# A change to a kernel

A Trainium2 kernel in raw Bass. Each change is traced through the code before it is run; then its result is given, and at the end why.

## The inputs

From the reference program:

~~~python
D_MODEL = 1024
BATCH = 1
SEQ = 1024
DEPTH = 1
MIX_WIDTH = D_MODEL
ATTN_HEAD_DIM = 64
ATTN_WIDTH = MIX_WIDTH // 2
ATTN_HEADS = ATTN_WIDTH // ATTN_HEAD_DIM
ATTN_KV_HEADS = ATTN_HEADS // 4
ATTN_KV_WIDTH = ATTN_KV_HEADS * ATTN_HEAD_DIM
WINDOW = 128
ATTN_BLOCK = 128
HGRN_KEY_DIM = 128
HGRN_WIDTH = MIX_WIDTH - ATTN_WIDTH
HGRN_HEADS = HGRN_WIDTH // HGRN_KEY_DIM
HGRN_VAL_DIM = HGRN_WIDTH // HGRN_HEADS
HGRN_KEY_WIDTH = HGRN_HEADS * HGRN_KEY_DIM
CHUNK = 64
IN_SPLITS = (ATTN_WIDTH, ATTN_KV_WIDTH, ATTN_KV_WIDTH, HGRN_KEY_WIDTH, HGRN_KEY_WIDTH, HGRN_WIDTH, HGRN_WIDTH)
IN_COLS = sum(IN_SPLITS)
IN_OFFSETS = tuple(int(s) for s in np.cumsum(IN_SPLITS)[:-1])
D_FF = ((8 * D_MODEL) // 3 + 255) // 256 * 256
CONV_WIDTH = 3
N_MOD = 6
EPS = 1e-6
POOL_WIDTH = D_MODEL // 2
POOL_WINDOWS = (2, 4, 8, 16)
N_POOL_GROUPS = len(POOL_WINDOWS)
POOL_GROUP_DIM = POOL_WIDTH // N_POOL_GROUPS
DIFF_HEAD_DIM = 64
N_DIFF_HEADS = D_MODEL // (4 * DIFF_HEAD_DIM)
def setup_inputs(seed=0):
    out = dict(first_inputs(seed))
    for name, value in second_inputs(seed + 1).items():
        if name != "x":
            out[name + "_2"] = value
    return out
def setup_inputs(seed=0):
    import zlib
    import numpy as np
    out = dict(_drawn_inputs(seed))
    spreads = {}
    factors = {'mix_norm_g': 3.098,
     'attn_sinks': 64.0,
     'attn_out_g': 9.968,
     'hgrn_lb_logits': 6.619,
     'hgrn_out_g': 5.482,
     'ffn_norm_g': 3.048,
     'conv_b': 8.0,
     'lam_q1_2': 5.934,
     'lam_k1_2': 5.034,
     'lam_q2_2': 64.0,
     'lam_k2_2': 64.0}
    for name, (base, spread) in spreads.items():
        noise = np.random.default_rng([zlib.crc32(name.encode()), seed]).standard_normal(out[name].shape)
        drawn = base * np.exp(spread * noise) if base else spread * noise
        out[name] = jnp.asarray(drawn.astype(out[name].dtype))
    for name, factor in factors.items():
        out[name] = (out[name] * factor).astype(out[name].dtype)
    return out
~~~

## The kernel

This version passes the check below. Parts that the changes do not touch are left out, as marked.

~~~python
import numpy as np
import concourse.bass as bass
from concourse import mybir
from concourse.alu_op_type import AluOpType as ALU
F32 = mybir.dt.float32
F32R = mybir.dt.float32r
U32 = mybir.dt.uint32
ACT = mybir.ActivationFunctionType
AX = mybir.AxisListType
P = 128
D = 1024
T = 1024
KD = D // P
NB = T // P
HALF = 512
FF = 2816
# ... lines 17 to 19 left out
HEADS = 4
DH = 64
WINDOWS = (2, 4, 8, 16)
LEVELS = 7
NEG = -1e30
FAR = 1e32
F_TINY = 2.0 ** -63
SLOPE_STEP = 2.0 ** (-8.0 / HEADS)
# ... lines 28 to 37 stand in the diff
                      ("hgrn_g", 4), ("ffn_g", 8), ("cw0", FT), ("cw1", FT), ("cw2", FT), ("cb", FT), ("final_g", 8),
                      ("pool_scale", 4), ("subln", 1), ("pre_g", 8), ("post_g", 8), ("fpre_g", 8), ("fpost_g", 8)):
# ... lines 40 to 42 left out
C_IDENT, C_AMASK, C_LMASK, C_DIST = 0, 128, 384, 384 + LEVELS * 64
C_CNT = C_DIST + T
NCONST = C_CNT + 4 * 16
U_IN, U_OUT = 0, IN_TILES
# ... lines 47 to 56 left out
def build(nc, wstream, x_t, ada, cols_d, const_d, sinks_d, lams_d, pool_mix, x_spill, out, upto=99):
    base = 16512
    K = 1024
# ... lines 60 to 62 left out
    w_hi = [at(f"w_hi{s}", [P, 1024], F32R, 8 * K + 4 * K * s) for s in range(2)]
    w_lo = [at(f"w_lo{s}", [P, 1024], F32R, 16 * K + 4 * K * s) for s in range(2)]
# ... lines 65 to 70 left out
    const = small("const", NCONST)
    cols = small("cols", NCOLS)
    sinks = small("sinks", 8)
    lams = small("lams", 256)
    ones = small("ones", 1)
# ... lines 76 to 80 left out
    lb = small("lb", 4)
    one_minus_lb = small("one_minus_lb", 4)
    subln8 = small("subln8", 1)
    neg_lam = small("neg_lam", 1)
    lam_s = small("lam_s", 4)
# ... lines 86 to 91 left out
    at_max = small("at_max", 8)
    at_neg = small("at_neg", 8)
    at_es = small("at_es", 8)
    at_sum = small("at_sum", 8)
    at_rec = small("at_rec", 8)
    at_ssq = small("at_ssq", 8)
    at_rms = small("at_rms", 8)
    at_rinv = small("at_rinv", 8)
# ... lines 100 to 109 left out
    h_hi = at("h_hi", [P, KD, T], F32R, A0)
    h_lo = at("h_lo", [P, KD, T], F32R, A0 + 32 * K)
    ada_first = at("ada_first", [P, ADA_FIRST, KD, ADA_CHUNK], F32, A0)
    hb = at("hb", [P, 16, T], F32, A0)
    XW0 = A0 + 64 * K
    xw = at("xw", [P, 26, T], F32, XW0)
    x = xw[:, 0:KD, :]
    W0 = XW0 + 32 * K
    def wk(name, shape, dtype, kib):
# ... lines 119 to 126 stand in the diff
    y_acc = wk("y_acc", [P, KD, T], F32, 4)
    conv_u = wk("conv_u", [P, T], F32, 32)
# ... lines 129 to 153 left out
    ps = [nc.alloc_psum_tensor(f"ps{s}", [P, T], F32) for s in range(4)]
    ident = const[:, C_IDENT:C_IDENT + P]
    def col(name, n=0, w=1):
        return cols[:, COLS[name][0] + n:COLS[name][0] + n + w]
    def colv(name):
        return cols[:, COLS[name][0]:COLS[name][0] + COLS[name][1]].rearrange("p (n a) -> p n a", a=1)
    def half(t, h):
        return t[:, h * HALF:(h + 1) * HALF]
    def sem(name):
        return nc.alloc_semaphore(name)
    class Chain:
# ... lines 165 to 168 left out
        def step(self, ins):
            ins.then_inc(self.s, 1)
            self.n += 1
        def wait(self, back=0):
            self.eng.wait_ge(self.s, self.value() - back if back else self.value())
        def enter(self, i, per):
            self.base, self.n, self.i, self.per = self.base + self.n, 0, i, per
        def leave(self, trips):
            assert self.n == self.per, (self.n, self.per)
            self.base, self.n, self.i = self.base + self.per * trips, 0, None
# ... lines 179 to 185 stand in the diff
    ada_rest_ready, ada_rest_acc, ada_rest_sum, mod_rest = (sem("ada_rest_ready"), sem("ada_rest_acc"),
                                                            sem("ada_rest_sum"), sem("mod_rest"))
    sq_ready, sq_added, stat_ready, rms_ready, rinv_ready, rb_ready = (
# ... lines 189 to 194 stand in the diff
    hg_vs, hg_vt, hg_v, hg_kt, hg_ktok, hg_kv, hg_ss, hg_s, hg_cp, hg_o, hg_oc, hg_sq = (
        sem(n) for n in ("hg_vs", "hg_vt", "hg_v", "hg_kt", "hg_ktok", "hg_kv", "hg_ss", "hg_s", "hg_cp", "hg_o",
                         "hg_oc", "hg_sq"))
    hg_sum, hg_root, hg_on, hg_ot, hg_done = (sem(n) for n in ("hg_sum", "hg_root", "hg_on", "hg_ot", "hg_done"))
# ... lines 199 to 205 stand in the diff
    ffn = [{n: sem(f"ffn{b}_{n}") for n in ("conv0", "conv", "silu", "act", "hi", "act_ready", "dn_full",
                                            "dn_free")} for b in (1, 2)]
    fin_x = sem("fin_x")
    spilled = sem("spilled")
    pl_free, pl_w, pl_pooled, pl_mixed, pl_hi, pl_ready = (
        sem(n) for n in ("pl_free", "pl_w", "pl_pooled", "pl_mixed", "pl_hi", "pl_ready"))
# ... lines 212 to 215 left out
        sem(n) for n in ("vd_t", "vd_ready", "df_qs", "df_s", "df_m", "df_ex", "df_a", "df_t", "df_atr",
                         "df_pv", "df_oc"))
# ... lines 218 to 221 left out
        sem(n) for n in ("o2_free", "x_back2", "post_scaled", "post_added"))
    lam_ready, lam_exp = sem("lam_ready"), sem("lam_exp")
    lam_loaded, sinks_loaded = sem("lam_loaded"), sem("sinks_loaded")
# ... lines 225 to 230 left out
    def _(sp):
        def load_unit(u, s, first=False):
            if not first:
                sp.wait_ge(w_split, 2 * u - 2)
# ... lines 235 to 247 stand in the diff
                load_unit(2 * i + s, s)
            load_ada(i)
        with sp.Fori(ADA_REST, UPTO.get(upto, UNITS) // 2) as i:
            for s in range(2):
                load_unit(2 * i + s, s)
    @block.gpsimd
# ... lines 254 to 259 stand in the diff
            if not first:
                pool.wait_ge(unit_done, u - 1)
            pool.tensor_tensor(w_hi[s][:, :], raw[s][:, :], ones[:, :].broadcast_to([P, 1024]),
                               ALU.mult).then_inc(w_split, 1)
# ... lines 264 to 272 left out
    def _(pe):
        def unit_tile(ps_out, s, nk, off, hi, lo, first_k=0, start=True, stop=True):
            for k in range(nk):
# ... lines 276 to 281 left out
                for h in range(2):
                    sl = slice(h * HALF, (h + 1) * HALF)
                    mm = pe.matmul(ps_out[:, sl], w_lo[s][:, wsl], hi[:, first_k + k, sl], start=False, stop=z)
            return mm
        def gemm_pair(i, u0, hi, lo, free):
            for s in range(2):
                pe.wait_ge(w_split, 2 * (2 * i + (u0 + s)) + 2)
# ... lines 289 to 301 stand in the diff
        def branch(u0, hi, lo, full, free):
            with pe.Fori(0, 2) as i:
                for s in range(2):
                    pe.wait_ge(w_split, 2 * (2 * i + (u0 + s)) + 2)
# ... lines 306 to 308 left out
        def norm(n):
            pe.wait_ge(sq_added, KD * (n + 1))
            for j in range(NB):
                mm = pe.matmul(ps[3][:, j:j + 1], sq_sum[:, j * P:(j + 1) * P], ones[:, :], start=True, stop=True)
            mm.then_inc(stat_ready, 1)
            pe.wait_ge(rinv_ready, n + 1)
            for j in range(NB):
                mm = pe.matmul(ps[2][:, j * P:(j + 1) * P], rinv[:, j:j + 1].broadcast_to([P, P]), ident,
                               start=True, stop=True)
            mm.then_inc(rb_ready, 1)
        def transposes(dst, src, n=NB):
            for j in range(n):
# ... lines 321 to 347 stand in the diff
            pe.wait_ge(hg_vs, h + 1)
            pe.wait_ge(hg_sq, h + 1)
# ... lines 350 to 384 left out
        for h in range(HEADS):
            pe.wait_ge(hg_on, h + 1)
            pe.wait_ge(hg_done, h - 1) if h >= 2 else None
# ... lines 388 to 442 stand in the diff
        first_pair(U_OUT, h_hi, h_lo, mixed_ready, 0)
        gemm(KD, U_OUT, h_hi, h_lo, out_free, first=1)
# ... lines 445 to 479 left out
        gemm(4, U_POOL, h_hi, h_lo, pl_free, first=1)
# ... lines 481 to 497 left out
        def diff_scores(h, i):
# ... lines 499 to 502 left out
            for c in range(2):
                rows = slice(DH * c, DH * (c + 1))
                for k0 in range(0, nk, HALF):
                    k1 = min(nk, k0 + HALF)
                    mm = pe.matmul(ps[c][:, k0:k1], df_q[rows, i % 2, :], df_k[rows, k0:k1], start=True, stop=True)
# ... lines 508 to 523 stand in the diff
            gate_half(h, 0)
# ... lines 525 to 547 left out
        first_pair(U_OUT2, h_hi, h_lo, mx_ready, 0, dst=(ps[2], ps[3]))
        gemm(KD, U_OUT2, h_hi, h_lo, o2_free, first=1)
# ... lines 550 to 556 left out
    def _(act):
        chain = Chain(act, act_chain)
        def norm(n, src, ready):
            for k in range(KD):
                ready(k)
                if k >= 2:
                    act.wait_ge(sq_added, KD * n + k - 1)
                act.activation(sq[k % 2][:, :], src[:, k, :], ACT.Square).then_inc(sq_ready, 1)
            act.wait_ge(stat_ready, n + 1)
            act.activation(rms[:, :], ps[3][:, 0:NB], ACT.Sqrt, bias=eps[:, :], scale=1.0 / D).then_inc(rms_ready, 1)
        def norm_split(m, shift=None):
            for k in range(KD):
# ... lines 569 to 601 stand in the diff
        k_e, k_tok, q_e, v_tok, v_stage = (hb[:, n, :] for n in (6, 7, 8, 9, 13))
        act.sem_inc(hg_sq, 1)
        with act.Fori(0, HEADS) as h:
            act.activation(v_stage, xw[:, T_I + h, :], ACT.Copy).then_inc(hg_vs, 1)
# ... lines 606 to 621 left out
            act.activation(d_s[0], ps[0][:, :], ACT.Square).then_inc(hg_oc, 1)
            act.activation(xw[:, T_I + h, :], ps[0][:, :], ACT.Copy).then_inc(hg_sq, 1)
        act.wait_ge(hg_sum, HEADS)
# ... lines 625 to 654 stand in the diff
        act.wait_ge(at_out, HEADS)
        act.dma_start(x, x_t).then_inc(x_back, 16)
        for k in range(KD):
            act.activation(h_hi[:, k, :], xw[:, T_G + k, :], ACT.Copy).then_inc(mixed_hi, 1)
# ... lines 659 to 713 left out
        for base_t, sc, dst in ((0, DH ** -0.5, qo), (4, 1.0, df_kv[:, :, 0, :]), (8, 1.0, vt)):
# ... lines 715 to 781 left out
    def _(dve):
        chain = Chain(dve, dve_chain)
# ... lines 784 to 790 left out
        def norm(n, added=KD - 1):
            for k in range(added, KD):
                add_square(n, k)
            dve.wait_ge(rms_ready, n + 1)
            dve.reciprocal(rinv[:, :], rms[:, :]).then_inc(rinv_ready, 1)
            dve.wait_ge(rb_ready, n + 1)
        def norm_split(m, src, gain, shift=None):
# ... lines 798 to 805 left out
            for k in range(KD):
                if k >= 2:
                    low(k - 2)
                    dve.wait_ge(h_ready, KD * m + k - 1)
                dve.scalar_tensor_tensor(sq[k % 2][:, :], src[:, k, :], gain(k), ps[2][:, :], ALU.mult,
# ... lines 811 to 829 stand in the diff
                for hh in range(2):
                    sl = slice(hh * w, (hh + 1) * w)
                    if k == 0:
                        ins = dve.tensor_scalar(dst[:, sl], src[:, k, sl], cond[:, 0:1], None, ALU.mult)
                    else:
                        chain.wait(1)
                        ins = dve.scalar_tensor_tensor(dst[:, sl], src[:, k, sl], cond[:, k:k + 1], dst[:, sl],
                                                       ALU.mult, ALU.add)
                    if inc is not None and k == KD - 1 and hh == 1:
# ... lines 839 to 873 stand in the diff
        chain.step(dve.memset(resets.rearrange("p (c t) -> p c t", c=NB)[:, :, 0:1], 0.0))
        chain.wait()
        dve.wait_ge(hg_act, 1)
        for h in range(HEADS):
            dve.tensor_scalar(xw[:, T_F + h, :], xw[:, T_F + h, :], one_minus_lb[:, h:h + 1], lb[:, h:h + 1],
# ... lines 879 to 884 stand in the diff
        lmask = const[:, C_LMASK:C_LMASK + LEVELS * 64].bitcast(U32).rearrange("p (l t) -> p l t", l=LEVELS)
        def copy_scores(h, lv):
            dve.wait_ge(const_ready, 16)
# ... lines 888 to 966 left out
        hg_gate(2)
# ... lines 968 to 1028 stand in the diff
            dve.wait_ge(mixed_hi, k + 1)
            dve.tensor_tensor(h_lo[:, k, :], xw[:, T_G + k, :], h_hi[:, k, :].bitcast(F32),
                              ALU.subtract).then_inc(mixed_ready, 1)
# ... lines 1032 to 1133 left out
        bias = const[:, C_DIST:C_DIST + T]
# ... lines 1135 to 1174 left out
        for first, gate in ((0, gate_a), (HEADS // 2, gate_b_tile)):
# ... lines 1176 to 1229 left out
        norm(4, added=0)
        dve.wait_ge(x_back2, 16)
        post(0, y2, "post_g", post_t, squares=5)
        norm(5, added=KD - 2)
# ... lines 1234 to 1261 left out
def up_units(w):
    k, n = w.shape
    return w.reshape(k // P, P, n // P, P).transpose(2, 1, 0, 3).reshape(n // P, P, k)
# ... lines 1265 to 1267 left out
def ffn_units(first, second, down):
    a, b = up_units(first), up_units(second)
    d = down.reshape(FG, 2, P, 2, 4, P).transpose(0, 3, 2, 4, 1, 5).reshape(FT, P, D)
    order = [a[0], b[0], a[1], b[1]]
    for i in range(1, FG):
        order += [a[2 * i], b[2 * i], d[2 * i - 2], d[2 * i - 1], a[2 * i + 1], b[2 * i + 1]]
    return np.stack(order + [d[FT - 2], d[FT - 1]])
def kernel(**inputs):
# ... lines 1276 to 1278 left out
    heads = np.arange(D // 2).reshape(2, HEADS, DH).transpose(1, 0, 2).reshape(-1)
    w_in, b_in = v["w_in"][0], v["b_in"][0]
# ... lines 1281 to 1291 stand in the diff
    assert wstream.shape == (UNITS, P, D)
    cw = v["conv_w"][0]
# ... lines 1294 to 1319 left out
~~~

## The check

Each version is built for the chip and then run in the instruction-level simulator with its race detector on. The run must end, and the outputs must be finite and agree with the reference within bounds. A version can fail by a data race, a semaphore race, a deadlock, NaN or inf, wrong values, a read of memory that it has not written, or a refusal by the build. The simulator fills memory that was never written with NaN and refuses most reads of bytes that still belong to an earlier tile. The race detector takes semaphore waits and drains, with what follows from them, as order. Queue order serves between TensorE's matmuls and transposes, except in the row-tile case below; on another engine it does not order a compute instruction's write after an earlier compute instruction's read, whatever the distance. It also counts as data races, when nothing orders them, two engines on one PSUM bank and 32-partition quadrant, reads included; two matmuls from different row tiles of one tiling mode into one bank and quadrant; and two Pool instructions in which different Q7 cores both read or both write the same 16 partitions, the cores being counted from each operand's start partition. A wait on an engine's compute instruction covers its earlier compute instructions. Most reads of SBUF or PSUM bytes last written under another tensor's name are refused, padding included.

## Change 1, to the kernel above

~~~diff
--- before.py
+++ after.py
@@ -28,10 +28,12 @@
 LAMBDA_INIT = 0.2
 T_F, T_Q, T_I, T_G, T_QA, T_KA, T_VA = 0, 4, 8, 12, 16, 20, 21
 IN_TILES = 22
+ATTN_UNITS = 6
 M_SHIFT, M_SCALE, M_GATE, M_SHIFT_F, M_SCALE_F, M_GATE_F = (8 * n for n in range(6))
 ADA_CHUNK = 512
 ADA_FIRST = 4
 ADA_REST = 8
+ADA_BLOCKS = ADA_REST - 3
 COLS = {}
 _n = 0
 for _name, _width in (("c", 8), ("ada_b", 48), ("mix_g", 8), ("b_in", 22), ("attn_g", 4), ("lb0", 4), ("lb1", 4),
@@ -119,8 +121,13 @@
         return at(name, shape, dtype, W0 + int(kib * K))
     def xk(name, shape, dtype, kib):
         return at(name, shape, dtype, XW0 + int(kib * K))
-    ada_rest = wk("ada_rest", [P, KD, ADA_CHUNK], F32, 56)
-    ada_acc = wk("ada_acc", [P, ADA_CHUNK], F32, 72)
+    ada_rest = xk("ada_rest", [P, KD, ADA_CHUNK], F32, 4 * T_G)
+    at_p = [xk(f"at_p{j}", [P, T], F32, 88 + 4 * j) for j in range(2)]
+    at_pt_s = [xk("at_pt0", [P, T], F32, 96), xw[:, T_VA, :]]
+    va_tok = xk("va_tok", [P, NB, P], F32, 100)
+    at_qs = xk("at_qs", [P, HALF], F32, 104)
+    at_ks = xk("at_ks", [P, 256], F32, 106)
+    at_scr = xk("at_scr", [P, NB, HALF], F32, 88)
     ada_acc4 = wk("ada_acc4", [P, ADA_FIRST, ADA_CHUNK], F32, 4)
     sq = [wk(f"sq{s}", [P, T], F32, 64 + 4 * s) for s in range(2)]
     sq_sum = wk("sq_sum", [P, T], F32, 0)
@@ -179,7 +186,8 @@
     raw_ready = [sem(f"raw_ready{s}") for s in range(2)]
     w_split = sem("w_split")
     unit_done = sem("unit_done")
-    cols_ready, const_ready, x_ready = sem("cols_ready"), sem("const_ready"), sem("x_ready")
+    cols_ready, const_ready = sem("cols_ready"), sem("const_ready")
+    x_ready = [sem(f"x_ready{j}") for j in range(2)]
     ada_first_ready = [sem(f"ada_first_ready{j}") for j in range(ADA_FIRST)]
     cond_ready, ones_ready, eps_ready = sem("cond_ready"), sem("ones_ready"), sem("eps_ready")
     ada_first_acc, ada_first_sum, mod_first = sem("ada_first_acc"), sem("ada_first_sum"), sem("mod_first")
@@ -189,6 +197,7 @@
         sem("sq_ready"), sem("sq_added"), sem("stat_ready"), sem("rms_ready"), sem("rinv_ready"), sem("rb_ready"))
     nrm_scaled, nrm_hi, h_ready = sem("nrm_scaled"), sem("nrm_hi"), sem("h_ready")
     in_free = sem("in_free")
+    fill_full, fill_used = sem("fill_full"), sem("fill_used")
     f_ready, g_ready, hg_act = sem("f_ready"), sem("g_ready"), sem("hg_act")
     hg_zero, hg_k, hg_b, hg_d, hg_qe, hg_e, hg_qem, hg_kem, hg_p = (
         sem(n) for n in ("hg_zero", "hg_k", "hg_b", "hg_d", "hg_qe", "hg_e", "hg_qem", "hg_kem", "hg_p"))
@@ -199,7 +208,7 @@
     va_t, va_ready = sem("va_t"), sem("va_ready")
     at_q, at_s, at_m, at_e, at_t, at_pt, at_o, at_done = (
         sem(n) for n in ("at_q", "at_s", "at_m", "at_e", "at_t", "at_pt", "at_o", "at_done"))
-    at_sumsq, at_root, at_on, at_ot, at_out = (sem(n) for n in ("at_sumsq", "at_root", "at_on", "at_ot", "at_out"))
+    at_root, at_inv, at_on, at_ot, at_out = (sem(n) for n in ("at_root", "at_inv", "at_on", "at_ot", "at_out"))
     mixed_hi, mixed_ready = sem("mixed_hi"), sem("mixed_ready")
     x_back = sem("x_back")
     out_free = sem("out_free")
@@ -235,13 +244,15 @@
             sp.dma_start(raw[s][:, :], wstream[u, :, :]).then_inc(raw_ready[s], 16)
         def load_ada(j, first=False):
             if not first:
-                sp.wait_ge(ada_rest_acc, j)
+                sp.wait_ge(ada_rest_sum, j)
             sp.dma_start(ada_rest[:, :, :], ada[ADA_FIRST + j, :, :, :]).then_inc(ada_rest_ready, 16)
         sp.dma_start(cols[:, :], cols_d).then_inc(cols_ready, 16)
-        sp.dma_start(x, x_t).then_inc(x_ready, 16)
-        for s in range(2):
-            load_unit(s, s, first=True)
-        sp.wait_ge(h_ready, KD)
+        for j in range(2):
+            sp.dma_start(x[:, 4 * j:4 * j + 4, :], x_t[:, 4 * j:4 * j + 4, :]).then_inc(x_ready[j], 16)
+        for j in range(ADA_FIRST):
+            sp.dma_start(ada_first[:, j, :, :], ada[j, :, :, :]).then_inc(ada_first_ready[j], 16)
+            if j % 2:
+                load_unit(j // 2, j // 2, first=True)
         load_ada(0, first=True)
         with sp.Fori(1, ADA_REST) as i:
             for s in range(2):
@@ -254,6 +265,13 @@
     def _(pool):
         pool.memset(ones[:, :], 1.0).then_inc(ones_ready, 1)
         pool.memset(eps[:, :], EPS).then_inc(eps_ready, 1)
+        for k in range(KD):
+            pool.wait_ge(sq_ready, k + 1)
+            if k == 0:
+                pool.tensor_copy(sq_sum[:, :], sq[0][:, :]).then_inc(sq_added, 1)
+            else:
+                pool.wait_ge(sq_added, k)
+                pool.tensor_tensor(sq_sum[:, :], sq_sum[:, :], sq[k % 2][:, :], ALU.add).then_inc(sq_added, 1)
         pool.wait_ge(ones_ready, 1)
         def split(u, s, i, first=False):
             pool.wait_ge(raw_ready[s], 16 * i + 16)
@@ -289,13 +307,27 @@
                 pe.wait_ge(free, 2 * i + (s + 1))
                 unit_tile(ps[s], s, KD, 0, hi, lo).then_inc(unit_done, 1)
         def first_pair(u0, hi, lo, ready, count, dst=(ps[0], ps[1])):
-            pe.wait_ge(w_split, 2 * u0 + 4)
-            for k in range(KD):
-                pe.wait_ge(ready, count + k + 1)
-                for s in range(2):
+            lead = 2
+            pe.wait_ge(w_split, 2 * u0 + 2)
+            for n in range(KD + lead):
+                for s, k in ((0, n), (1, n - lead)):
+                    if not 0 <= k < KD:
+                        continue
+                    if s == 0:
+                        pe.wait_ge(ready, count + k + 1)
+                    elif k == 0:
+                        pe.wait_ge(w_split, 2 * u0 + 4)
                     mm = unit_tile(dst[s], s, 1, k * P, hi, lo, first_k=k, start=(k == 0), stop=(k == KD - 1))
                     if k == KD - 1:
                         mm.then_inc(unit_done, 1)
+        def unit_half(dst, s, hf, hi, lo):
+            sl = slice(hf * HALF, (hf + 1) * HALF)
+            for k in range(KD):
+                wsl = slice(k * P, (k + 1) * P)
+                pe.matmul(dst, w_hi[s][:, wsl], hi[:, k, sl], start=(k == 0), stop=False)
+                pe.matmul(dst, w_hi[s][:, wsl], lo[:, k, sl], start=False, stop=False)
+                mm = pe.matmul(dst, w_lo[s][:, wsl], hi[:, k, sl], start=False, stop=(k == KD - 1))
+            return mm
         def gemm(units, u0, hi, lo, free, first=0):
             with pe.Fori(first, units // 2) as i:
                 gemm_pair(i, u0, hi, lo, free)
@@ -321,27 +353,89 @@
                 mm = pe.transpose(dst[:, j * P:(j + 1) * P], src[:, j * P:(j + 1) * P], ident)
             return mm
         pe.wait_ge(ones_ready, 1)
+        pe.wait_ge(const_ready, 16)
+        norm(0)
         pe.wait_ge(ada_first_acc, 1)
         for j in range(16):
             mm = pe.matmul(ps[3][:, 16 + j:17 + j], ada_acc4[:, j // 4, (j % 4) * P:(j % 4 + 1) * P], ones[:, :],
                            start=True, stop=True)
         mm.then_inc(ada_first_sum, 1)
-        pe.wait_ge(const_ready, 16)
-        norm(0)
+        def ada_chunk(j):
+            pe.wait_ge(ada_rest_acc, j + 1)
+            for n in range(4):
+                mm = pe.matmul(ps[3][:, HALF + n:HALF + n + 1], ada_rest[:, 0, n * P:(n + 1) * P], ones[:, :],
+                               start=True, stop=True)
+            mm.then_inc(ada_rest_sum, 1)
         pe.wait_ge(mod_first, 1)
         first_pair(U_IN, h_hi, h_lo, h_ready, 0)
-        with pe.Fori(1, ADA_REST + 1) as i:
+        ada_chunk(0)
+        with pe.Fori(1, ATTN_UNITS // 2) as i:
             gemm_pair(i, U_IN, h_hi, h_lo, in_free)
-            pe.wait_ge(ada_rest_acc, i)
-            for j in range(4):
-                mm = pe.matmul(ps[3][:, j:j + 1], ada_acc[:, j * P:(j + 1) * P], ones[:, :], start=True, stop=True)
-            mm.then_inc(ada_rest_sum, 1)
-        with pe.Fori(ADA_REST + 1, IN_TILES // 2) as i:
-            gemm_pair(i, U_IN, h_hi, h_lo, in_free)
+            ada_chunk(i)
+        pe.wait_ge(in_free, 2 + 1)
+        transposes(ps[2], xw[:, T_VA, :]).then_inc(va_t, 1)
+        def fill(n, f):
+            if f % 2 == 0:
+                pe.wait_ge(w_split, 4 * n + (2 * (U_IN + ATTN_UNITS + f // 2) + 2))
+            pe.wait_ge(fill_used, 4 * n + (f + 1))
+            mm = unit_half(half(ps[3], 1), f // 2, f % 2, h_hi, h_lo)
+            mm.then_inc(unit_done if f % 2 else fill_full, 1)
+        def window(n, first=False, with_ada=False):
+            kcs = (1,) if first else (0, 1)
+            def turn(j):
+                pe.wait_ge(at_e, 2 * n + (j + 1))
+                pe.wait_ge(at_pt, 2 * n + (j + 1))
+                for kc in kcs:
+                    for g in range(HEADS):
+                        mm = pe.transpose(ps[2][:, (kc * HEADS + g) * P:(kc * HEADS + g + 1) * P],
+                                          at_p[j][:, g * 256 + kc * P:g * 256 + (kc + 1) * P], ident)
+                mm.then_inc(at_t, 1)
+            def values(j):
+                pe.wait_ge(at_pt, 2 * n + (j + 2))
+                if not first:
+                    pe.wait_ge(at_done, 2 * n + (j - 1))
+                for g in range(HEADS):
+                    for kc in kcs:
+                        rhs = (va_tok[:, 0, DH * j:DH * (j + 1)] if first
+                               else va_tok[:, n + (kc - 1), DH * j:DH * (j + 1)])
+                        mm = pe.matmul(ps[3][:, j * 256 + g * DH:j * 256 + (g + 1) * DH],
+                                       at_pt_s[j][:, (kc * HEADS + g) * P:(kc * HEADS + g + 1) * P], rhs,
+                                       start=(kc == kcs[0]), stop=(kc == 1))
+                mm.then_inc(at_o, 1)
+            pe.wait_ge(at_q, n + 1)
+            for j in range(2):
+                rows = slice(DH * j, DH * (j + 1))
+                for g in range(HEADS):
+                    if first:
+                        mm = pe.matmul(ps[j][:, g * 256 + P:(g + 1) * 256], at_qs[rows, g * P:(g + 1) * P],
+                                       xw[rows, T_KA, 0:P], start=True, stop=True)
+                    else:
+                        mm = pe.matmul(ps[j][:, g * 256:(g + 1) * 256], at_qs[rows, g * P:(g + 1) * P],
+                                       at_ks[rows, :], start=True, stop=True)
+                mm.then_inc(at_s, 1)
+            if with_ada:
+                pe.wait_ge(mod_rest, n + 3)
+            fill(n, 0)
+            fill(n, 1)
+            turn(0)
+            fill(n, 2)
+            values(0)
+            turn(1)
+            fill(n, 3)
+            values(1)
+            if with_ada:
+                pe.wait_ge(fill_used, 4 * n + 5)
+                ada_chunk(n + 3)
+        window(0, first=True, with_ada=True)
+        with pe.Fori(1, ADA_BLOCKS) as n:
+            window(n, with_ada=True)
+        pe.wait_ge(mod_rest, ADA_REST)
+        with pe.Fori(ADA_BLOCKS, NB) as n:
+            window(n)
         if upto < 2:
             return
-        pe.wait_ge(in_free, IN_TILES + 2)
-        pe.wait_ge(mod_rest, ADA_REST)
+        pe.wait_ge(at_done, 2 * NB)
+        pe.wait_ge(fill_used, 4 * NB + 1)
         k_f, b_c, d_s, p_s = hb[:, 0, :], hb[:, 1, :], (hb[:, 2, :], hb[:, 3, :]), (hb[:, 4, :], hb[:, 5, :])
         k_e, k_tok, q_e, v_tok, s_t, state, v_stage = (hb[:, n, :] for n in (6, 7, 8, 9, 10, 11, 13))
         with pe.Fori(0, HEADS) as h:
@@ -388,55 +482,11 @@
             transposes(ps[h % 2], hb[:, h % 2, :]).then_inc(hg_ot, 1)
         if upto < 3:
             return
-        pe.wait_ge(hg_done, HEADS)
-        transposes(ps[0], xw[:, T_VA, :]).then_inc(va_t, 1)
-        pe.wait_ge(va_ready, 1)
-        q_s, k_s, p_t = hb[:, 4, 0:HALF], hb[:, 4, HALF:HALF + 256], [hb[:, 7 + j, :] for j in range(2)]
-        at_p = [hb[:, 5 + j, :] for j in range(2)]
-        va_tok = hb[:, 3, :].rearrange("p (n f) -> p n f", n=NB)
-        def window(n, first=False):
-            kcs = (1,) if first else (0, 1)
-            pe.wait_ge(at_q, n + 1)
-            pe.wait_ge(va_ready, 1)
-            for j in range(2):
-                for g in range(HEADS):
-                    rows = slice(DH * j, DH * (j + 1))
-                    if first:
-                        mm = pe.matmul(ps[j][:, g * 256 + P:(g + 1) * 256], q_s[rows, g * P:(g + 1) * P],
-                                       xw[rows, T_KA, 0:P], start=True, stop=True)
-                    else:
-                        mm = pe.matmul(ps[j][:, g * 256:(g + 1) * 256], q_s[rows, g * P:(g + 1) * P],
-                                       k_s[rows, :], start=True, stop=True)
-                mm.then_inc(at_s, 1)
-            for j in range(2):
-                pe.wait_ge(at_e, 2 * n + (j + 1))
-                if not (first and j == 0):
-                    pe.wait_ge(at_pt, 2 * n + j)
-                for kc in kcs:
-                    for g in range(HEADS):
-                        mm = pe.transpose(ps[2][:, (kc * HEADS + g) * P:(kc * HEADS + g + 1) * P],
-                                          at_p[j][:, g * 256 + kc * P:g * 256 + (kc + 1) * P], ident)
-                mm.then_inc(at_t, 1)
-                pe.wait_ge(at_pt, 2 * n + (j + 1))
-                if not first:
-                    pe.wait_ge(at_done, 2 * n + (j - 1))
-                for g in range(HEADS):
-                    for kc in kcs:
-                        rhs = (va_tok[:, 0, DH * j:DH * (j + 1)] if first
-                               else va_tok[:, n + (kc - 1), DH * j:DH * (j + 1)])
-                        mm = pe.matmul(ps[3][:, j * HALF + g * DH:j * HALF + (g + 1) * DH],
-                                       p_t[j][:, (kc * HEADS + g) * P:(kc * HEADS + g + 1) * P], rhs,
-                                       start=(kc == kcs[0]), stop=(kc == 1))
-                mm.then_inc(at_o, 1)
-        window(0, first=True)
-        with pe.Fori(1, NB) as n:
-            window(n)
-        at_oall = hb[:, 9:13, :].rearrange("p a n -> p (a n)").rearrange("p (n g f) -> p n g f", n=NB, g=HEADS)
         pe.wait_ge(at_on, 1)
         for g in range(HEADS):
             pe.wait_ge(at_out, g - 1) if g >= 2 else None
             for n in range(NB):
-                mm = pe.transpose(ps[g % 2][:, n * P:(n + 1) * P], at_oall[:, n, g, :], ident)
+                mm = pe.transpose(ps[2 + g % 2][:, n * P:(n + 1) * P], xw[:, T_QA + g, n * P:(n + 1) * P], ident)
             mm.then_inc(at_ot, 1)
         if upto < 4:
             return
@@ -508,16 +558,10 @@
             mm.then_inc(df_s, 1)
         def gate_half(h, i):
             s, hf = i // 2 % 2, i % 2
-            sl = slice(hf * HALF, (hf + 1) * HALF)
-            dst = half(ps[3], 1)
             if hf == 0:
                 pe.wait_ge(w_split, 8 * h + (2 * (U_GATE + i // 2) + 2))
             pe.wait_ge(gate_tanh, NB * h + (i + 1))
-            for k in range(KD):
-                wsl = slice(k * P, (k + 1) * P)
-                pe.matmul(dst, w_hi[s][:, wsl], h_hi[:, k, sl], start=(k == 0), stop=False)
-                pe.matmul(dst, w_hi[s][:, wsl], h_lo[:, k, sl], start=False, stop=False)
-                mm = pe.matmul(dst, w_lo[s][:, wsl], h_hi[:, k, sl], start=False, stop=(k == KD - 1))
+            mm = unit_half(half(ps[3], 1), s, hf, h_hi, h_lo)
             mm.then_inc(unit_done if hf else gate_full, 1)
         with pe.Fori(0, HEADS) as h:
             diff_scores(h, 0)
@@ -569,33 +613,73 @@
                 act.wait_ge(nrm_scaled, KD * m + k + 1)
                 act.activation(h_hi[:, k, :], sq[k % 2][:, :], ACT.Identity,
                                bias=(mod[:, shift + k:shift + k + 1] if shift is not None else 0.0)).then_inc(nrm_hi, 1)
-        for j in range(ADA_FIRST):
-            act.dma_start(ada_first[:, j, :, :], ada[j, :, :, :]).then_inc(ada_first_ready[j], 16)
         act.dma_start(const[:, :], const_d).then_inc(const_ready, 16)
         act.dma_start(sinks[:, :], sinks_d.partition_broadcast(P)).then_inc(sinks_loaded, 16)
         act.dma_start(lams[:, :], lams_d.partition_broadcast(P)).then_inc(lam_loaded, 16)
         act.wait_ge(cols_ready, 16)
         act.activation(cond[:, :], col("c", 0, 8), ACT.Silu).then_inc(cond_ready, 1)
+        act.wait_ge(eps_ready, 1)
+        norm(0, x, lambda k: act.wait_ge(x_ready[k // 4], 16))
+        act.wait_ge(mod_first, 1)
+        norm_split(0, M_SHIFT)
+        act.sem_inc(in_free, 2)
+        for s, t in enumerate((T_VA, T_KA)):
+            act.wait_ge(unit_done, U_IN + s + 1)
+            act.activation(xw[:, t, :], ps[s][:, :], ACT.Identity, bias=col("b_in", t)).then_inc(in_free, 1)
+        with act.Fori(1, ATTN_UNITS // 2) as i:
+            for s in range(2):
+                act.wait_ge(unit_done, 2 * i + (U_IN + s + 1))
+                act.wait_ge(cols_ready, 16)
+                act.activation(xw[:, 2 * i + (T_QA + s - 2), :], ps[s][:, :], ACT.Identity,
+                               bias=colv("b_in")[:, 2 * i + (T_QA + s - 2), :]).then_inc(in_free, 1)
         act.wait_ge(lam_ready, 1)
         act.activation(lb[:, :], one_minus_lb[:, :], ACT.Sigmoid).then_inc(lam_exp, 1)
         act.activation(lam_s[:, 2:4], lam_s[:, 0:2], ACT.Exp).then_inc(lam_exp, 1)
-        act.wait_ge(eps_ready, 1)
-        norm(0, x, lambda k: act.wait_ge(x_ready, 16))
-        act.wait_ge(mod_first, 1)
-        norm_split(0, M_SHIFT)
-        act.sem_inc(in_free, 2)
-        with act.Fori(0, IN_TILES // 2) as i:
-            for s in range(2):
-                act.wait_ge(unit_done, 2 * i + (U_IN + s + 1))
+        act.wait_ge(va_t, 1)
+        act.activation(va_tok[:, :, :], ps[2][:, :].rearrange("p (n f) -> p n f", n=NB), ACT.Copy).then_inc(at_pt, 1)
+        act.sem_inc(fill_used, 1)
+        def window(n, first=False):
+            lo = P if first else 0
+            def exps(j):
+                act.wait_ge(at_m, 2 * n + (j + 1))
+                for g in range(HEADS):
+                    part = at_p[j][:, g * 256 + lo:(g + 1) * 256]
+                    act.activation(part, part, ACT.Exp, bias=at_neg[:, 4 * j + g:4 * j + g + 1],
+                                   accum_out=at_sum[:, 4 * j + g:4 * j + g + 1])
+                act.activation(at_es[:, 4 * j:4 * j + 4], at_es[:, 4 * j:4 * j + 4], ACT.Exp).then_inc(at_e, 1)
+            def turned(j):
+                act.wait_ge(at_t, 2 * n + (j + 1))
+                act.activation(at_pt_s[j][:, 4 * lo:], ps[2][:, 4 * lo:], ACT.Copy).then_inc(at_pt, 1)
+            def filled(f):
+                s, hf = f // 2, f % 2
+                if hf:
+                    act.wait_ge(unit_done, 2 * n + (U_IN + ATTN_UNITS + s + 1))
+                else:
+                    act.wait_ge(fill_full, 2 * n + (s + 1))
                 act.wait_ge(cols_ready, 16)
-                act.activation(xw[:, 2 * i + s, :], ps[s][:, :], ACT.Identity,
-                               bias=colv("b_in")[:, 2 * i + s, :]).then_inc(in_free, 1)
-        if upto < 2:
-            return
-        act.wait_ge(in_free, IN_TILES + 2)
+                act.activation(xw[:, 2 * n + s, hf * HALF:(hf + 1) * HALF], half(ps[3], 1), ACT.Identity,
+                               bias=colv("b_in")[:, 2 * n + s, :]).then_inc(fill_used, 1)
+            exps(0)
+            filled(0)
+            exps(1)
+            filled(1)
+            turned(0)
+            filled(2)
+            turned(1)
+            filled(3)
+        window(0, first=True)
+        with act.Fori(1, ADA_BLOCKS) as n:
+            window(n)
+        act.wait_ge(fill_used, 4 * ADA_BLOCKS + 1)
         act.activation(xw[:, T_F:T_F + 4, :], xw[:, T_F:T_F + 4, :], ACT.Sigmoid).then_inc(hg_act, 1)
         act.activation(xw[:, T_Q:T_Q + 4, :], xw[:, T_Q:T_Q + 4, :], ACT.Silu).then_inc(hg_act, 1)
+        with act.Fori(ADA_BLOCKS, NB) as n:
+            window(n)
+        if upto < 2:
+            return
+        act.wait_ge(fill_used, 4 * NB + 1)
         act.activation(xw[:, T_G:T_G + 4, :], xw[:, T_G:T_G + 4, :], ACT.Silu).then_inc(hg_act, 1)
+        act.wait_ge(at_done, 2 * NB)
         act.wait_ge(f_ready, 2 * HEADS)
         act.activation(xw[:, 22:26, :], xw[:, 22:26, :], ACT.Ln).then_inc(g_ready, 1)
         b_c, d_s, p_s = hb[:, 1, :], (hb[:, 2, :], hb[:, 3, :]), (hb[:, 4, :], hb[:, 5, :])
@@ -625,30 +709,22 @@
         act.activation(hg_rms[:, :], hg_ssq[:, :], ACT.Sqrt, bias=eps[:, :], scale=1.0 / P).then_inc(hg_root, 1)
         if upto < 3:
             return
-        va_stage = hb[:, 3, :]
-        act.wait_ge(va_t, 1)
-        act.activation(va_stage, ps[0][:, :], ACT.Copy).then_inc(va_ready, 1)
-        at_p = [hb[:, 5 + j, :] for j in range(2)]
-        p_t = [hb[:, 7 + j, :] for j in range(2)]
-        def window(n, first=False):
-            lo = P if first else 0
-            for j in range(2):
-                act.wait_ge(at_m, 2 * n + (j + 1))
-                for g in range(HEADS):
-                    part = at_p[j][:, g * 256 + lo:(g + 1) * 256]
-                    act.activation(part, part, ACT.Exp, bias=at_neg[:, 4 * j + g:4 * j + g + 1],
-                                   accum_out=at_sum[:, 4 * j + g:4 * j + g + 1])
-                act.activation(at_es[:, 4 * j:4 * j + 4], at_es[:, 4 * j:4 * j + 4], ACT.Exp).then_inc(at_e, 1)
-                act.wait_ge(at_t, 2 * n + (j + 1))
-                act.activation(p_t[j][:, 4 * lo:], ps[2][:, 4 * lo:], ACT.Copy).then_inc(at_pt, 1)
-        window(0, first=True)
-        with act.Fori(1, NB) as n:
-            window(n)
-        act.wait_ge(at_sumsq, NB)
+        act.wait_ge(hg_d, 8 * HEADS)
+        act.wait_ge(at_done, 2 * NB)
+        o_blocks = xw[:, T_QA:T_QA + 4, :].rearrange("p g (n f) -> p n g f", n=NB)
+        for n in range(NB):
+            ins = act.activation(at_scr[:, n, :].rearrange("p (g f) -> p g f", g=HEADS), o_blocks[:, n, :, :], ACT.Square,
+                                 accum_out=at_ssq[:, n:n + 1])
+        ins.then_inc(at_root, 1)
+        act.wait_ge(at_root, 1)
         act.activation(at_rms[:, :], at_ssq[:, :], ACT.Sqrt, bias=eps[:, :], scale=1.0 / (4 * P)).then_inc(at_root, 1)
+        act.wait_ge(at_inv, 1)
+        for n in range(NB):
+            ins = act.activation(o_blocks[:, n, :, :], o_blocks[:, n, :, :], ACT.Copy, scale=at_rinv[:, n:n + 1])
+        ins.then_inc(at_on, 1)
         for g in range(HEADS):
             act.wait_ge(at_ot, g + 1)
-            act.activation(xw[:, T_QA + g, :], ps[g % 2][:, :], ACT.Copy, scale=col("attn_g", g)).then_inc(at_out, 1)
+            act.activation(xw[:, T_QA + g, :], ps[2 + g % 2][:, :], ACT.Copy, scale=col("attn_g", g)).then_inc(at_out, 1)
         if upto < 4:
             return
         act.wait_ge(hg_done, HEADS)
@@ -811,19 +887,6 @@
                                          ALU.mult).then_inc(nrm_scaled, 1)
             low(KD - 2)
             low(KD - 1)
-        dve.wait_ge(cols_ready, 16)
-        dve.wait_ge(lam_loaded, 16)
-        chain.step(dve.tensor_tensor(one_minus_lb[:, :], col("lb0", 0, 4), col("lb1", 0, 4), ALU.subtract))
-        chain.step(dve.tensor_tensor_reduce(lams[:, 0:64], lams[:, 0:64], lams[:, 64:128], 1.0, 0.0, ALU.mult,
-                                            ALU.add, lam_s[:, 0:1]))
-        dve.tensor_tensor_reduce(lams[:, 128:192], lams[:, 128:192], lams[:, 192:256], 1.0, 0.0, ALU.mult,
-                                 ALU.add, lam_s[:, 1:2]).then_inc(lam_ready, 1)
-        dve.wait_ge(lam_exp, 2)
-        chain.step(dve.tensor_scalar(one_minus_lb[:, :], lb[:, :], -1.0, 1.0, ALU.mult, ALU.add))
-        chain.step(dve.tensor_tensor(neg_lam[:, :], lam_s[:, 3:4], lam_s[:, 2:3], ALU.subtract))
-        chain.step(dve.tensor_scalar(subln8[:, :], col("subln"), 1.0 - LAMBDA_INIT, None, ALU.mult))
-        chain.wait()
-        chain.step(dve.tensor_scalar(neg_lam[:, :], neg_lam[:, :], -LAMBDA_INIT, None, ALU.add))
         def ada_sum(dst, src, inc=None):
             w = ADA_CHUNK // 2
             for k in range(KD):
@@ -839,35 +902,108 @@
                         ins.then_inc(inc, 1)
                     else:
                         chain.step(ins)
+        dve.wait_ge(cols_ready, 16)
         dve.wait_ge(cond_ready, 1)
         for j in range(ADA_FIRST):
             dve.wait_ge(ada_first_ready[j], 16)
             ada_sum(ada_acc4[:, j, :], ada_first[:, j, :, :], ada_first_acc if j == ADA_FIRST - 1 else None)
+            if j == ADA_FIRST - 2:
+                norm(0, added=KD)
         dve.wait_ge(ada_first_sum, 1)
         chain.step(dve.tensor_tensor(mod[:, 0:16], ps[3][:, 16:32], col("ada_b", 0, 16), ALU.add))
         chain.wait()
         dve.scalar_tensor_tensor(gain_m[:, :], mod[:, M_SCALE:M_SCALE + 8], 1.0, col("mix_g", 0, 8), ALU.add,
                                  ALU.mult).then_inc(mod_first, 1)
-        norm(0, added=0)
         dve.wait_ge(mod_first, 1)
         norm_split(0, x, lambda k: gain_m[:, k:k + 1], M_SHIFT)
+        dve.wait_ge(lam_loaded, 16)
+        chain.step(dve.tensor_tensor(one_minus_lb[:, :], col("lb0", 0, 4), col("lb1", 0, 4), ALU.subtract))
+        chain.step(dve.tensor_tensor_reduce(lams[:, 0:64], lams[:, 0:64], lams[:, 64:128], 1.0, 0.0, ALU.mult,
+                                            ALU.add, lam_s[:, 0:1]))
+        dve.tensor_tensor_reduce(lams[:, 128:192], lams[:, 128:192], lams[:, 192:256], 1.0, 0.0, ALU.mult,
+                                 ALU.add, lam_s[:, 1:2]).then_inc(lam_ready, 1)
+        dve.wait_ge(lam_exp, 2)
+        chain.step(dve.tensor_scalar(one_minus_lb[:, :], lb[:, :], -1.0, 1.0, ALU.mult, ALU.add))
+        chain.step(dve.tensor_tensor(neg_lam[:, :], lam_s[:, 3:4], lam_s[:, 2:3], ALU.subtract))
+        chain.step(dve.tensor_scalar(subln8[:, :], col("subln"), 1.0 - LAMBDA_INIT, None, ALU.mult))
+        chain.wait()
+        chain.step(dve.tensor_scalar(neg_lam[:, :], neg_lam[:, :], -LAMBDA_INIT, None, ALU.add))
         mod_v = mod[:, 16:48].rearrange("p (j n) -> p j n", n=4)
         ada_b_v = col("ada_b", 16, 32).rearrange("p (j n) -> p j n", n=4)
-        with dve.Fori(0, ADA_REST) as j:
-            chain.enter(j, 2 * KD - 1)
+        ADA_STEPS = 2 * KD - 1
+        def ada_products(j):
             dve.wait_ge(ada_rest_ready, 16 * j + 16)
-            ada_sum(ada_acc, ada_rest, ada_rest_acc)
-            chain.leave(ADA_REST)
+            ada_sum(ada_rest[:, 0, :], ada_rest, ada_rest_acc)
+        def ada_mod(j):
             dve.wait_ge(ada_rest_sum, j + 1)
-            dve.tensor_tensor(mod_v[:, j, :], ps[3][:, 0:4], ada_b_v[:, j, :], ALU.add).then_inc(mod_rest, 1)
+            dve.tensor_tensor(mod_v[:, j, :], ps[3][:, HALF:HALF + 4], ada_b_v[:, j, :], ALU.add).then_inc(mod_rest, 1)
+        ada_products(0)
+        ada_mod(0)
+        with dve.Fori(1, ATTN_UNITS // 2) as i:
+            chain.enter(i - 1, ADA_STEPS)
+            ada_products(i)
+            chain.leave(ATTN_UNITS // 2 - 1)
+            ada_mod(i)
+        k_s = at_ks[:, :]
+        q_s = at_qs[:, :].rearrange("p (g t) -> p g t", g=HEADS)
+        p_v = [at_p[j][:, :].rearrange("p (g t) -> p g t", g=HEADS) for j in range(2)]
+        o_v = xw[:, T_QA:T_QA + 4, :].rearrange("p g (n j f) -> p n g j f", n=NB, j=2)
+        amask = const[:, C_AMASK:C_AMASK + 256].rearrange("p (a t) -> p a t", a=1)
+        dve.wait_ge(sinks_loaded, 16)
+        dve.wait_ge(in_free, ATTN_UNITS + 2)
+        WIN = 10
+        def window(n, first=False, with_ada=False):
+            lo = P if first else 0
+            w = 256 - lo
+            q_in = xw[:, T_QA:T_QA + 4, 0:P] if first else xw[:, T_QA:T_QA + 4, bass.ds(n * P, P)]
+            if not first:
+                dve.tensor_copy(k_s, xw[:, T_KA, bass.ds(n * P - P, 256)])
+            dve.tensor_scalar(q_s, q_in, DH ** -0.5, None, ALU.mult).then_inc(at_q, 1)
+            for j in range(2):
+                hd = slice(4 * j, 4 * j + 4)
+                dve.wait_ge(at_s, 2 * n + (j + 1))
+                chain.step(dve.tensor_tensor(p_v[j][:, :, lo:], ps[j][:, :].rearrange("p (g t) -> p g t", g=HEADS)[:, :, lo:],
+                                             amask[:, :, lo:].broadcast_to([P, HEADS, w]), ALU.add))
+                chain.wait()
+                chain.step(dve.tensor_reduce(at_max[:, hd], p_v[j][:, :, lo:], AX.X, ALU.max))
+                chain.wait()
+                chain.step(dve.tensor_tensor(at_max[:, hd], at_max[:, hd], sinks[:, hd], ALU.max))
+                chain.wait()
+                dve.tensor_tensor(at_es[:, hd], sinks[:, hd], at_max[:, hd], ALU.subtract)
+                dve.tensor_scalar(at_neg[:, hd], at_max[:, hd], -1.0, None, ALU.mult).then_inc(at_m, 1)
+            if with_ada:
+                ada_products(n + 3)
+            for j in range(2):
+                hd = slice(4 * j, 4 * j + 4)
+                dve.wait_ge(at_e, 2 * n + (j + 1))
+                chain.step(dve.tensor_tensor(at_sum[:, hd], at_sum[:, hd], at_es[:, hd], ALU.add))
+                chain.wait()
+                chain.step(dve.reciprocal(at_rec[:, hd], at_sum[:, hd]))
+                chain.wait()
+                dve.wait_ge(at_o, 2 * n + (j + 1))
+                o_out = o_v[:, 0, :, j, :] if first else o_v[:, n, :, j, :]
+                dve.tensor_tensor(o_out, ps[3][:, j * 256:(j + 1) * 256].rearrange("p (g f) -> p g f", g=HEADS),
+                                  at_rec[:, hd].rearrange("p (g a) -> p g a", a=1).broadcast_to([P, HEADS, DH]),
+                                  ALU.mult).then_inc(at_done, 1)
+            if with_ada:
+                ada_mod(n + 3)
+        window(0, first=True, with_ada=True)
+        with dve.Fori(1, ADA_BLOCKS) as n:
+            chain.enter(n - 1, WIN + ADA_STEPS)
+            window(n, with_ada=True)
+            chain.leave(ADA_BLOCKS - 1)
         dve.wait_ge(mod_rest, ADA_REST)
         dve.scalar_tensor_tensor(gain_f[:, :], mod[:, M_SCALE_F:M_SCALE_F + 8], 1.0, col("ffn_g", 0, 8), ALU.add,
                                  ALU.mult).then_inc(mod_rest, 1)
+        with dve.Fori(ADA_BLOCKS, NB) as n:
+            chain.enter(n - ADA_BLOCKS, WIN)
+            window(n)
+            chain.leave(NB - ADA_BLOCKS)
         if upto < 2:
             return
         k_f, b_c, d_s, p_s = hb[:, 0, :], hb[:, 1, :], (hb[:, 2, :], hb[:, 3, :]), (hb[:, 4, :], hb[:, 5, :])
         k_e, q_e, s_t, state, resets = (hb[:, n, :] for n in (6, 8, 10, 11, 12))
-        dve.wait_ge(in_free, IN_TILES + 2)
+        dve.wait_ge(unit_done, IN_TILES)
         chain.step(dve.memset(resets, 1.0))
         chain.step(dve.memset(s_t, 0.0))
         chain.wait(1)
@@ -879,6 +1015,7 @@
                               ALU.mult, ALU.add).then_inc(f_ready, 1)
         for h in range(HEADS):
             dve.wait_ge(f_ready, h + 1)
+            dve.wait_ge(at_done, 2 * NB)
             dve.tensor_scalar(xw[:, 22 + h, :], xw[:, T_F + h, :], F_TINY, None, ALU.max).then_inc(f_ready, 1)
         dve.wait_ge(hg_act, 3)
         dve.wait_ge(g_ready, 1)
@@ -968,61 +1105,8 @@
         hg_gate(3)
         if upto < 3:
             return
-        k_s = hb[:, 4, HALF:HALF + 256]
-        q_s = hb[:, 4, 0:HALF].rearrange("p (g t) -> p g t", g=HEADS)
-        at_p = [hb[:, 5 + j, :].rearrange("p (g t) -> p g t", g=HEADS) for j in range(2)]
-        at_oall = hb[:, 9:13, :].rearrange("p a n -> p (a n)").rearrange("p (n g j f) -> p n g j f", n=NB, g=HEADS, j=2)
-        at_scr = hb[:, 13, 0:HALF]
-        amask = const[:, C_AMASK:C_AMASK + 256].rearrange("p (a t) -> p a t", a=1)
-        dve.wait_ge(sinks_loaded, 16)
-        WIN = 10
-        def window(n, first=False):
-            lo = P if first else 0
-            w = 256 - lo
-            q_in = xw[:, T_QA:T_QA + 4, 0:P] if first else xw[:, T_QA:T_QA + 4, bass.ds(n * P, P)]
-            if not first:
-                dve.tensor_copy(k_s, xw[:, T_KA, bass.ds(n * P - P, 256)])
-            dve.tensor_scalar(q_s, q_in, DH ** -0.5, None, ALU.mult).then_inc(at_q, 1)
-            for j in range(2):
-                hd = slice(4 * j, 4 * j + 4)
-                dve.wait_ge(at_s, 2 * n + (j + 1))
-                chain.step(dve.tensor_tensor(at_p[j][:, :, lo:], ps[j][:, :].rearrange("p (g t) -> p g t", g=HEADS)[:, :, lo:],
-                                             amask[:, :, lo:].broadcast_to([P, HEADS, w]), ALU.add))
-                chain.wait()
-                chain.step(dve.tensor_reduce(at_max[:, hd], at_p[j][:, :, lo:], AX.X, ALU.max))
-                chain.wait()
-                chain.step(dve.tensor_tensor(at_max[:, hd], at_max[:, hd], sinks[:, hd], ALU.max))
-                chain.wait()
-                dve.tensor_tensor(at_es[:, hd], sinks[:, hd], at_max[:, hd], ALU.subtract)
-                dve.tensor_scalar(at_neg[:, hd], at_max[:, hd], -1.0, None, ALU.mult).then_inc(at_m, 1)
-            for j in range(2):
-                hd = slice(4 * j, 4 * j + 4)
-                dve.wait_ge(at_e, 2 * n + (j + 1))
-                chain.step(dve.tensor_tensor(at_sum[:, hd], at_sum[:, hd], at_es[:, hd], ALU.add))
-                chain.wait()
-                chain.step(dve.reciprocal(at_rec[:, hd], at_sum[:, hd]))
-                chain.wait()
-                dve.wait_ge(at_o, 2 * n + (j + 1))
-                o_out = at_oall[:, 0, :, j, :] if first else at_oall[:, n, :, j, :]
-                dve.tensor_tensor(o_out, ps[3][:, j * HALF:j * HALF + 256].rearrange("p (g f) -> p g f", g=HEADS),
-                                  at_rec[:, hd].rearrange("p (g a) -> p g a", a=1).broadcast_to([P, HEADS, DH]),
-                                  ALU.mult).then_inc(at_done, 1)
-        window(0, first=True)
-        with dve.Fori(1, NB) as n:
-            chain.enter(n - 1, WIN)
-            window(n)
-            chain.leave(NB - 1)
-        dve.wait_ge(at_done, 2 * NB)
-        o_flat = hb[:, 9:13, :].rearrange("p a n -> p (a n)").rearrange("p (n f) -> p n f", n=NB)
-        for n in range(NB):
-            dve.tensor_tensor_reduce(at_scr, o_flat[:, n, :], o_flat[:, n, :], 1.0, 0.0, ALU.mult, ALU.add,
-                                     at_ssq[:, n:n + 1]).then_inc(at_sumsq, 1)
-            dve.wait_ge(at_sumsq, n + 1)
-        dve.wait_ge(at_root, 1)
-        chain.step(dve.reciprocal(at_rinv[:, :], at_rms[:, :]))
-        chain.wait()
-        dve.tensor_tensor(o_flat, o_flat, at_rinv[:, :].rearrange("p (n a) -> p n a", a=1).broadcast_to([P, NB, HALF]),
-                          ALU.mult).then_inc(at_on, 1)
+        dve.wait_ge(at_root, 2)
+        dve.reciprocal(at_rinv[:, :], at_rms[:, :]).then_inc(at_inv, 1)
         if upto < 4:
             return
         for k in range(KD):
@@ -1281,11 +1365,13 @@
     offs = np.cumsum([0, 512, 128, 128, 512, 512, 512, 512])
     seg = {n: np.arange(offs[i], offs[i + 1]) for i, n in enumerate(("qa", "ka", "va", "q", "f", "i", "g"))}
     order = np.concatenate([seg["f"], seg["q"], seg["i"], seg["g"], heads, seg["ka"], seg["va"]])
+    in_units = up_units(w_in[:, order])
+    in_units = np.concatenate([in_units[[T_VA, T_KA]], in_units[T_QA:T_KA], in_units[:T_QA]])
     rows_out = np.concatenate([np.arange(512, 1024), heads])
     w2 = v["w_in_2"][0]
     wu, wd = v["w_up"][0], v["w_down"][0]
     wstream = np.concatenate([
-        up_units(w_in[:, order]), up_units(v["w_out"][0][rows_out]), ffn_units(wu[:, :FF], wu[:, FF:], wd),
+        in_units, up_units(v["w_out"][0][rows_out]), ffn_units(wu[:, :FF], wu[:, FF:], wd),
         up_units(w2[:, 0:512]), branch_units(v["w_branch_a_2"][0]), up_units(w2[:, 512:2048]),
         up_units(w2[:, 2048:4096]), branch_units(v["w_branch_b_2"][0]),
         up_units(v["w_out_2"][0]), ffn_units(v["w_ffn_gate_2"][0], v["w_ffn_up_2"][0], v["w_ffn_down_2"][0])])
~~~

### Trace

1. Hunks in order.
 - ATTN_UNITS = 6, ADA_BLOCKS = 5.
 - `ada_rest` moves to XW0+48K, `ada_acc` goes. New: `at_p` 88/92K, `at_pt0` 96K, `va_tok` 100K, `at_qs` 104K, `at_ks` 106K, `at_scr` 88K; `at_pt_s[1]` is xw tile 21.
 - `x_ready` becomes two semaphores; `fill_full`, `fill_used`, `at_inv` are added.
 - SP: x in halves, `ada_first` loads, `load_ada` now waits `ada_rest_sum`.
 - Pool: adds the first norm's squares into `sq_sum`.
 - PE: `first_pair` staggered, `unit_half`, `ada_chunk` to ps[3] columns 512..515, windows with `fill` into the upper half of ps[3] and attention values at `j * 256`, final transposes to ps[2]/ps[3].
 - ACT: input evacuation, windows, at_ssq by `accum_out`.
 - DVE: order changed, windows moved forward, output into xw[T_QA].
 - Host: units for VA, KA, QA come first.

2. Early buffers. x covers XW0..32K, `sq_sum` 32..36K, `ada_acc4` 36..44K, `ada_rest` 48..64K, `sq` 96..104K. `load_ada(0, first=True)` without a wait touches none of the others. `va_tok` and `at_pt0` reuse the sq bytes only after `va_t`, behind all of `h_ready`. Each new name is written before its read: `at_qs` and `at_ks` by DVE before `at_q` (the first window reads xw for keys), `at_p` by DVE before the exp. The first window writes and reads only columns 512.. of `at_pt_s`. The end of `at_ks` is XW0+107K, against XW0+106K for the old `ada_acc`; A0 is left out, so no total can be formed.

3. Startup ordering. Pool adds k after `sq_ready` k+1 and its own `sq_added` k; ACT waits `sq_added` k-1 before reusing sq[k % 2]; PE waits 8. DVE joins `norm(0, added=KD)` after its third chunk and waits only for ACT and PE, neither of which waits for the fourth chunk before `rb_ready`. ACT's ps[3] columns 0..7 read precedes `rinv_ready`, so the PE write at 16..31 in the same bank is ordered.

4. Ada chunks. Is the in-place sum safe? `dst` is block 0 of `ada_rest`; k = 0 scales it in place, later k read other blocks, with `chain.wait(1)`. For j = 1, SP waits `ada_rest_sum` 1, after PE has read chunk 0, and PE waited `ada_rest_acc` 1. Middle: chunk 3 in window 0 needs units 6 and 7 loaded ahead of it in SP's i = 3, the same units that window's fills need. Last: chunk 7 in window 4, units 14 and 15. Tiles 12..15 are first written by ACT in windows 6 and 7, after that PE read.

5. Chain counts. A window has 2×3 + 2×2 = 10 steps, ada 15, so `WIN + ADA_STEPS` = 25 matches. Trips are 2, 4 and 3, as each `leave` says.

6. Deadlock question for window n. `fill_used` starts at 1. fill(0) waits 4n+1, fill(1) 4n+2 (ACT `filled(0)` after `exps(0)`), turn(0) waits `at_e` 2n+1 and `at_pt` 2n+1, fill(2) waits 4n+3, values(0) waits `at_pt` 2n+2, turn(1) waits `at_e` 2n+2 and `at_pt` 2n+2, fill(3) 4n+4, values(1) `at_pt` 2n+3. ACT's order is exps 0, filled 0, exps 1, filled 1, turned 0, filled 2, turned 1, filled 3. Each wait is met by work ahead of it; n = 0, 4 and 7 give the same shape. `unit_done` 2n+7 and 2n+8 fit units 6+2n and 7+2n. No cycle.

7. Upper bank of ps[3] (bank 7). Columns 512..1023 hold fills and the ada results. ACT evacuates each fill before the next through `fill_used`; `ada_chunk` waits `fill_used` 4n+5; the next window's fill waits `mod_rest` n+4, which follows the DVE read. After window 4, `pe.wait_ge(mod_rest, ADA_REST)` does it. These accesses are ordered.

8. Lower bank of ps[3] (bank 6). The removed code wrote at `j * HALF`, so j = 0 was in bank 6 and j = 1 in bank 7. The new line is `ps[3][:, j * 256 + g * DH:...]`: j = 0 fills columns 0..255 and j = 1 columns 256..511. One bank holds 512 fp32 per partition, so both are bank 6, on all four quadrants. The wait is still `pe.wait_ge(at_done, 2 * n + (j - 1))`, and none when `first`.
 - Window n, j = 0: the last DVE reader is (n-1, 1), `at_done` 2n. The printed wait asks only 2n-1, but `pe.wait_ge(at_q, n + 1)` waits on a DVE instruction issued after it, and the check lets that cover earlier ones. Ordered.
 - Window n, j = 1: the DVE reader to fear is (n, 0), `at_done` 2n+1, and the wait asks 2n. For n = 1 that is 2 where 3 is the count after the read; for n = 7, 14 where 15 is. For n = 0 there is no wait.

9. Could another wait order that pair? After values(0) increments `at_o` to 2n+1, DVE does the multiply reading `ps[3][:, 0:256]` and increments `at_done`. PE meanwhile passes turn(1), fill(n, 3) and values(1). Their waits are `at_e` 2n+2, `at_pt` 2n+2, `fill_used` 4n+4 and `at_pt` 2n+3, all incremented by ACT. ACT's own waits in the window are `at_m`, `fill_full`, `unit_done`, `at_t` and `cols_ready`: `at_m` comes from DVE before the multiply, `cols_ready` from SP's first load, the others from PE. With ada, `mod_rest` n+3 was satisfied before the window's fills. No path leads from the DVE multiply for j = 0 to the PE matmuls for j = 1. The reverse is not ordered either: DVE waited only `at_o` 2n+1, and the j = 1 increment is 2n+2. The Trainium skill's page on PSUM says a TensorE write and a VectorE read in one bank and quadrant collide even at disjoint columns. The pair is unordered from window 0 on.

10. Remaining places. `o_v` writes block n of xw[T_QA] after q for block n was read, ordered through `at_q`, PE and `at_o`; its (j f) order matches the later transposes. `at_scr` overlies xw tiles 22..25 after `hg_d` reaches 32; the last readers of those tiles are in left-out lines. The host order VA, KA, QA, then tiles 0..15 agrees with ACT's destinations.

11. Weighing. Startup, the ada stream and the fill handshake close. Step 9 stands on every schedule as a missing order, first met in window 0 between DVE's j = 0 multiply and PE's j = 1 value matmuls in bank 6. The expected result is a report of a PSUM bank data race by the race detector, ahead of any comparison of values.

Verdict before the run: it fails with a data race (chance of passing: 4 in 100).

### Result

The version deadlocked.

~~~text
DeadlockException: Deadlock detected!
simulate(): machine quiescent with 33 timeline(s) still parked — deadlock:
  core 0 I-442: parked on SemWait { wait: SyncWait { sync_type: semaphore, id: 119, ant_name: Some("ada_rest_acc"), wait_mode: sem_ge_imm, wait_value: Some(1), wait_reg: None }, receive_overhead_ns: 29 }
  core 0 I-4540: parked on SemWait { wait: SyncWait { sync_type: semaphore, id: 103, ant_name: Some("unit_done"), wait_mode: sem_ge_reg, wait_value: None, wait_reg: Some("Activation_tmp_4537") }, receive_overhead_ns: 4 }
  core 0 I-5808: parked on SemWait { wait: SyncWait { sync_type: semaphore, id: 238, ant_name: Some("lam_exp"), wait_mode: sem_ge_imm, wait_value: Some(2), wait_reg: None }, receive_overhead_ns: 7 }
[cut]
~~~

## Trying a fix

The first parked line is PE in ada_chunk(0): it wants ada_rest_acc 1, which DVE's ada_products(0) gives. DVE is parked before that on lam_exp 2. ACT would give both increments, but the change put them behind its Fori(1, ATTN_UNITS // 2) loop, where it is parked on unit_done; the loop's first wait is for 3. PE's gemm_pair(1) gives that only after ada_chunk(0), so the three waits form a cycle. The list is cut after these. This repair frees lam_exp without unit 2: the lambda activations go before the loop, since lam_ready needs only DVE's work after norm_split(0). Steps 8 and 9 hold too: DVE's j = 0 read and PE's j = 1 writes in bank 6 need at_done 2n+1, so that wait is raised as well.

~~~diff
--- before.py
+++ after.py
@@ -393,6 +393,6 @@
             def values(j):
                 pe.wait_ge(at_pt, 2 * n + (j + 2))
-                if not first:
-                    pe.wait_ge(at_done, 2 * n + (j - 1))
+                if not (first and j == 0):
+                    pe.wait_ge(at_done, 2 * n + j)
                 for g in range(HEADS):
                     for kc in kcs:
@@ -627,4 +627,7 @@
             act.wait_ge(unit_done, U_IN + s + 1)
             act.activation(xw[:, t, :], ps[s][:, :], ACT.Identity, bias=col("b_in", t)).then_inc(in_free, 1)
+        act.wait_ge(lam_ready, 1)
+        act.activation(lb[:, :], one_minus_lb[:, :], ACT.Sigmoid).then_inc(lam_exp, 1)
+        act.activation(lam_s[:, 2:4], lam_s[:, 0:2], ACT.Exp).then_inc(lam_exp, 1)
         with act.Fori(1, ATTN_UNITS // 2) as i:
             for s in range(2):
@@ -633,7 +636,4 @@
                 act.activation(xw[:, 2 * i + (T_QA + s - 2), :], ps[s][:, :], ACT.Identity,
                                bias=colv("b_in")[:, 2 * i + (T_QA + s - 2), :]).then_inc(in_free, 1)
-        act.wait_ge(lam_ready, 1)
-        act.activation(lb[:, :], one_minus_lb[:, :], ACT.Sigmoid).then_inc(lam_exp, 1)
-        act.activation(lam_s[:, 2:4], lam_s[:, 0:2], ACT.Exp).then_inc(lam_exp, 1)
         act.wait_ge(va_t, 1)
         act.activation(va_tok[:, :, :], ps[2][:, :].rearrange("p (n f) -> p n f", n=NB), ACT.Copy).then_inc(at_pt, 1)
~~~

ACT now reaches the lambda activations after the first pair, DVE gets lam_exp 2 and forms chunk 0, and PE goes on to unit 2. The new at_done 2n+1 wait closes no cycle: DVE's j = 0 multiply needs at_e 2n+1, at_o 2n+1 and chunk n+3, whose load needs nothing from window n. What remains is risk in left-out lines, above all the readers of the tiles under at_scr and the users of ps[2] and ps[3] before the final transposes. Chance of passing: 73 in 100.

The patched version passed the check.

The run confirms that no wait stays parked with both repairs in; neither repair was tested alone, and the patched version was not run on a chip. The patch cures the cycle and the missing bank order. It gives up the overlap of DVE's j = 0 multiply with PE's j = 1 value matmuls. "lam_ready needs only DVE's work after norm_split(0)" is not exact: DVE also waits `lam_loaded` 16, from a DMA that ACT issues before `norm(0)`, so the wait adds no cycle. DVE's `lam_exp` wait and its readers could instead move behind DVE's `ATTN_UNITS` loop; that was not run.

## Why change 1 failed

The deciding rule is from the code: no wait may depend on an increment queued behind it through other engines. In the earlier passing kernel ACT and DVE both did the lambda work before `norm(0)`, ahead of anything that needed an input unit. A chip would hang too, since the Trainium skill's page on debugging hangs names unsatisfiable semaphore waits as a cause (not run there).

The trace in hindsight. No step visited the moved `lam_ready` / `lam_exp` exchange. Step 1 passed over it as "DVE: order changed", step 3 followed only `norm(0, added=KD)`, and step 6 ran the deadlock question for the windows alone. Step 4 took `ada_rest_acc` as reachable without asking what precedes `ada_products(0)` on DVE. Step 11's "Startup, the ada stream and the fill handshake close" was therefore false for startup and for the first chunk.

Steps 8 and 9 hold by the printed code: the j = 0 read and the j = 1 write in one PSUM bank were unordered, and the patched version orders them. No run reported that race, because window 0's values come after the point where PE parks. "On every schedule" was right about the missing order, but no schedule of the failing version reaches it.

To carry over. When a change moves a wait or an increment to another place in an engine's stream, list every wait ahead of each increment on all engines in that stretch and look for a cycle before examining later phases.
